# A change to a kernel

A Trainium2 kernel in raw Bass. Each change is traced through the code before it is run; then its result is given, and at the end why.

## The inputs

From the reference program:

~~~python
D_MODEL = 2048
BATCH = 1
SEQ = 256
DEPTH = 1
N_MIXERS = 2
N_META = 16
CONV_WIDTH = 31
HEAD_DIM = 64
N_HEADS = D_MODEL // HEAD_DIM
N_KV_HEADS = N_HEADS // 8
GROUP = N_HEADS // N_KV_HEADS
WINDOW = 128
BLOCK = 128
N_BUCKETS = 32
MAX_DISTANCE = 128
D_FF = ((8 * D_MODEL + 3 * 256 - 1) // (3 * 256)) * 256
QKV_WIDTH = (N_HEADS + 2 * N_KV_HEADS) * HEAD_DIM
RMS_EPS = 1e-6
LN_EPS = 1e-5
NEG_INF = -1e30
CHUNK = 64
FOX_HEADS = 8
FOX_HEAD_DIM = 128
FOX_WIDTH = FOX_HEADS * FOX_HEAD_DIM
Q_BLOCK = 128
FORGET_BIAS_INIT = 3.0
POOL_WINDOWS = (2, 4, 8, 16)
POOL_GROUPS = len(POOL_WINDOWS)
POOL_WIDTH = 1024
POOL_GROUP_DIM = POOL_WIDTH // POOL_GROUPS
N_BRANCHES = 2
IN_SPLITS = (
    FOX_WIDTH,
    2 * FOX_WIDTH,
    3 * FOX_WIDTH,
    3 * FOX_WIDTH + FOX_HEADS,
    3 * FOX_WIDTH + FOX_HEADS + POOL_WIDTH,
)
IN_COLS = 3 * FOX_WIDTH + FOX_HEADS + POOL_WIDTH + N_BRANCHES * D_MODEL
PEER_HEADS = 8
PEER_KEYS = 128
PEER_EXPERTS = PEER_KEYS * PEER_KEYS
def setup_inputs(seed=0):
    out = dict(first_inputs(seed))
    for name, value in second_inputs(seed + 1).items():
        if name != "x":
            out[name + "_2"] = value
    return out
def setup_inputs(seed=0):
    import zlib
    import numpy as np
    out = dict(_drawn_inputs(seed))
    spreads = {}
    factors = {'norm_ffn_post': 3.568,
     'norm1_g_2': 5.072,
     'q_norm_g_2': 8.0,
     'k_norm_g_2': 22.011,
     'pool_scale_2': 17.574,
     'norm2_g_2': 30.344}
    for name, (base, spread) in spreads.items():
        noise = np.random.default_rng([zlib.crc32(name.encode()), seed]).standard_normal(out[name].shape)
        drawn = base * np.exp(spread * noise) if base else spread * noise
        out[name] = jnp.asarray(drawn.astype(out[name].dtype))
    for name, factor in factors.items():
        out[name] = (out[name] * factor).astype(out[name].dtype)
    return out
~~~

## The kernel

This version passes the check below. Parts that the changes do not touch are left out, as marked.

~~~python
from contextlib import ExitStack, contextmanager
import numpy as np
import concourse.bass as bass
from concourse import mybir
D = 2048
T, META = 256, 16
TT = T // 128
KT = D // 128
L = META + T
FF = 5632
TAPS = 31
HEADS, HD = 8, 128
POOL_W = 1024
POOL_WINDOWS = (2, 4, 8, 16)
PADP = 16
PH, TOPK, NKEYS = 8, 16, 128
SLOTS = PH * TOPK
DENSE = 32
RMS_EPS, LN_EPS = 1e-6, 1e-5
# ... lines 20 to 26 left out
COL = {}
for _name, _n in COLUMNS:
    COL[_name] = sum(n for _, n in COLUMNS[:len(COL)])
NCOLS = sum(n for _, n in COLUMNS)
# ... lines 31 to 33 left out
def per_round(**signals):
    full, empty = signals.pop("full", {}), signals.pop("empty", {})
    out = dict(signals)
    out.update({f"full{b}": k for b, k in full.items()})
    out.update({f"empty{b}": k for b, k in empty.items()})
    if "used" in out:
        out["split"] = out["hi"] = out["used"]
        out["quad"] = out["used"] // 4
    return out
def each(banks, k=1):
    return {b: k for b in banks}
PER_ROUND = {
# ... lines 46 to 52 stand in the diff
    "qk": per_round(used=4, full=each((0, 1, 2)), empty=each(range(4))),
    "forget": per_round(z_step=2, z_ln=1, logf=1, full=each((6, 7)), empty=each((6, 7))),
    "qknorm": per_round(qsq=1, root=1, qkn=1, full=each((6, 7)), empty=each((6, 7))),
    "v": per_round(used=4, full={4: 1}, empty=each((4, 5))),
    "cum": per_round(lfb=1, full={6: 1}, empty={6: 1}),
    "score": per_round(full=each(range(4)), empty=each(range(4))),
    "softmax": per_round(negmax=1, exp=1, prob=2),
# ... lines 60 to 99 left out
class Counts:
    def __init__(self):
        self.base, self.low = {}, {}
    def after(self, key, k):
        base = self.base.get(key, 0)
        assert isinstance(base, int) or self.low.get(key, 0) + k > 0, (key, k)
        return base + k
    @contextmanager
    def rounds(self, engine, stage, times=1, **own):
        per = {**PER_ROUND[stage], **own}
        start, low = dict(self.base), dict(self.low)
        if times == 1:
            yield 0
            start, low = self.base, self.low
        else:
            with engine.Fori(0, times) as i:
                self.base = {**start, **{key: start.get(key, 0) + i * k for key, k in per.items()}}
                yield i
        self.base = {**start, **{key: start.get(key, 0) + times * k for key, k in per.items()}}
        self.low = {**low, **{key: low.get(key, 0) + times * k for key, k in per.items()}}
    def past(self, stage, times=1):
        for key, k in PER_ROUND[stage].items():
            self.base[key] = self.base.get(key, 0) + times * k
            self.low[key] = self.low.get(key, 0) + times * k
def wait(engine, semaphore, value):
    if not (isinstance(value, int) and value <= 0):
        engine.wait_ge(semaphore, value)
def two_layers(nc, stream, dense_u, columns, x, meta, b_out, g_mix_post, g_ffn_post, g_norm2, w_forget,
# ... lines 128 to 130 left out
    K = 1024
    at = (nc.sbuf_base + 63) // 64 * 64
    names = set()
    def place(name, shape, offset, dt=f32):
        assert name not in names
        names.add(name)
        return nc.alloc_sbuf_tensor_at(name, shape, dt, offset=offset)
    def keep(name, shape, dt=f32):
        nonlocal at
        t = place(name, shape, at, dt)
        at += (int(np.prod(shape[1:])) * 4 + 63) // 64 * 64
        return t
    before_cols = at
    cols = keep("s_cols", [128, NCOLS])
# ... lines 145 to 147 left out
    ones = keep("s_ones", [128, 128])
    tri_ones = keep("s_tri_ones", [128, 2 * 128])
    causal = keep("s_causal", [128, 128])
    before_group = at
    group_sb = keep("s_group_w", [128, 4, 2, 256])
    before_wf = at
    wf_raw = keep("s_wf_raw", [128, KT, HEADS])
# ... lines 155 to 161 stand in the diff
    den = keep("s_den", [128, TT * HEADS])
    inv_count = keep("s_inv_count", [128, 16])
    inv_count_i = keep("s_inv_count_i", [128, 16], mybir.dt.int32)
    xres = keep("s_xres", [128, TT, D])
    ring0 = at
    raw = [keep(f"s_raw{i}", [128, 2048]) for i in range(4)]
    w_hi = [keep(f"s_w_hi{i}", [128, 2048], f32r) for i in range(2)]
    w_lo = [keep(f"s_w_lo{i}", [128, 2048], f32r) for i in range(2)]
    a_hi = keep("s_a_hi", [128, KT, L], f32r)
    a_lo = keep("s_a_lo", [128, KT, L], f32r)
    S = at
    a_f = place("s_a_f", [128, KT, L], S - 2 * ((KT * L * 4 + 63) // 64 * 64))
    xs = place("s_xs", [128, TT, D], S + 16 * K)
    xs0 = place("s_xs0", [128, TT, D], S + 0)
    meta_sb = place("s_meta", [META, D], S + 16 * K)
    cvg = place("s_cvg", [128, 4, TAPS - 1 + L], S + 0)
    cacc = place("s_cacc", [128, 2, T], S + 5 * K)
    sig = place("s_sig", [128, 4, L], S + 9 * K)
    cvo = place("s_cvo", [128, KT, T], S + 16 * K)
# ... lines 181 to 186 stand in the diff
    yrow = place("s_yrow", [128, TT, D], S + 0)
    gained = place("s_gained", [128, TT, D], S + 32 * K)
    sg = place("s_sg", [128, 2, T], S + 32 * K)
    hf = place("s_hf", [128, 4, T], S + 34 * K)
    h_hi = place("s_h_hi", [128, 4, T], S + 38 * K, f32r)
    h_lo = place("s_h_lo", [128, 4, T], S + 42 * K, f32r)
    qk = place("s_qk", [128, 2 * HEADS, T], S + 0)
    vrow = place("s_vrow", [128, TT, HEADS * HD], S + 16 * K)
    pin = place("s_pin", [128, 8, PADP + T], S + 24 * K)
# ... lines 196 to 216 left out
    NU, NV, NW, NH, BATCH, LAG = 4, 8, 4, 4, 4, 4
    ROUTES, GROUPS = TT * PH, TOPK // BATCH
# ... lines 219 to 267 left out
    with ExitStack() as ctx:
        bank = [ctx.enter_context(nc.psum_tensor(f"bank{b}", [128, 512], f32)) for b in range(8)]
        def sem(name):
            return ctx.enter_context(nc.semaphore(name))
        raw_loaded = [sem(f"raw_loaded{i}") for i in range(4)]
        hi_ready = sem("hi_ready")
        split_ready = sem("split_ready")
        xs_late_ready = sem("xs_late_ready")
        panel_used = sem("panel_used")
        bank_full = [sem(f"bank_full{b}") for b in range(8)]
        bank_empty = [sem(f"bank_empty{b}") for b in range(8)]
        dve_passed = sem("dve_passed")
        dve_step = sem("dve_step")
# ... lines 281 to 284 left out
        const_ready, stat_clear = sem("const_ready"), sem("stat_clear")
        evac_hi = sem("evac_hi")
        ssq_ready = sem("ssq_ready")
        ms_ready = sem("ms_ready")
        root_ready = sem("root_ready")
        rstd_ready = sem("rstd_ready")
# ... lines 291 to 298 stand in the diff
        hhi_ready, hlo_ready = sem("hhi_ready"), sem("hlo_ready")
        wfhi_ready, wflo_ready = sem("wfhi_ready"), sem("wflo_ready")
        counts_ready = sem("counts_ready")
        z_step, z_ln, logf_ready = sem("z_step"), sem("z_ln"), sem("logf_ready")
        qsq_ready, qkn_ready = sem("qsq_ready"), sem("qkn_ready")
# ... lines 304 to 324 left out
        def _(sp):
# ... lines 326 to 328 left out
            sp.dma_start(cols[:, :], columns).then_inc(cols_loaded, 16)
            for s in range(4):
                sp.dma_start(raw[s][:, :], stream[s]).then_inc(raw_loaded[s], 16)
            panels = stream.rearrange("(q s) p n -> q s p n", s=4)
            with sp.Fori(1, NPANELS // 4) as q:
                for s in range(4):
                    sp.wait_ge(panel_used, q * 4 + (s - 4 + 1 + 1))
                    sp.dma_start(raw[s][:, :], panels[bass.ds(q, 1), s].rearrange("a p n -> (a p) n"))\
                        .then_inc(raw_loaded[s], 16)
            for d in range(2 * DENSE):
                if d == DENSE:
                    sp.wait_ge(panel_used, NPANELS + 1 + DENSE)
                    sp.dma_start(xn_late[:, :], put_by[0]).then_inc(xn_back, 16)
                    sp.dma_start(xres_late[:, :], put_by[1]).then_inc(xres_back, 16)
                sp.wait_ge(panel_used, NPANELS + 1 + d + 1 - (2 if d >= 2 else 4))
                src = dense_u[d] if d < DENSE else expert_v[(d - DENSE) * NKEYS:(d - DENSE + 1) * NKEYS, :]
                sp.dma_start(raw[d % 2][:, :], src).then_inc(raw_loaded[d % 2], 16)
            for t in range(TT):
                for c in range(4):
                    sp.wait_ge(out_ready, 4 * t + c + 1)
                    part = slice(c * 512, (c + 1) * 512)
                    sp.dma_start(out[t * 128:(t + 1) * 128, part], out_row[:, t, part]).then_inc(stored, 16)
            sp.wait_ge(stored, 16 * 4 * TT)
        @block.gpsimd
        def _(pool):
            n = Counts()
            pool.memset(ident[:, :], 0.0).then_inc(pool_step, 1)
            pool.memset(ones[:, :], 1.0).then_inc(pool_step, 1)
# ... lines 357 to 359 left out
            pool.memset(a_lo[:, :, T:L].bitcast(f32), 0.0).then_inc(pool_step, 1)
# ... lines 361 to 372 left out
            pool.dma_start(group_sb[:, :, :, :], group_w).then_inc(small_loaded, 16)
            def step(ins):
                ins.then_inc(pool_step, 1)
                n.base["pool_step"] += 1
# ... lines 377 to 383 stand in the diff
            link(pool.memset(pin[:, :, 0:PADP], 0.0))
            for g, w in enumerate(POOL_WINDOWS):
                src, s = pin[:, 2 * g:2 * g + 2, :], 1
                own = src
                for k in range(g + 1):
                    dst = (win_a, win_b)[k % 2][:, :, :]
                    low = 2 * s - 1
                    link(pool.tensor_tensor(dst[:, :, low:], src[:, :, low:], src[:, :, low - s:PADP + T - s], ALU.add))
                    src, s = dst, 2 * s
                early = slice(PADP, PADP + w - 1)
                late = slice(PADP + w - 1, PADP + T)
                some = mixed[:, 2 * g:2 * g + 2, :]
                step(pool.tensor_scalar(some[:, :, w - 1:], src[:, :, late], 1.0 / w, None, ALU.mult))
# ... lines 397 to 403 stand in the diff
            pool.wait_ge(xn_ready, TT)
            pool.dma_start(put_by[0], xn[:, 1, :]).then_inc(late_stored, 16)
            pool.dma_start(put_by[1], xres[:, 1, :]).then_inc(late_stored, 16)
            pool.wait_ge(panel_used, NPANELS + 1)
            def gather_u(k):
# ... lines 409 to 412 left out
                wait(pool, dot_ready, k + 1 - NU)
# ... lines 414 to 416 left out
            def gather_v(k):
# ... lines 418 to 425 left out
                wait(pool, v_used, (k - NV) // 4 + 1)
# ... lines 427 to 435 left out
        def _(act):
            n = Counts()
            def col(name, k):
                return cols[:, COL[name] + k:COL[name] + k + 1]
            def split_hi(c):
                s = (c + 1) % 4
                act.wait_ge(raw_loaded[s], n.after("quad", (c + 1) // 4 + 1) * 16)
                act.wait_ge(panel_used, n.after("used", c))
                act.activation(w_hi[s % 2][:, :], raw[s][:, :], ACT.Copy).then_inc(hi_ready, 1)
            def sums_of_squares(src, junk, ready=None):
                for t in range(TT):
                    if ready:
                        act.wait_ge(ready[0], n.after(ready[1], t + 1))
                    ins = act.activation(junk[:, t, :], src[:, t, :], ACT.Square, accum_out=stat[:, t:t + 1])
                ins.then_inc(ssq_ready, 1)
            def root(k, width=TT):
                act.wait_ge(ms_ready, n.after("ms", k))
                act.activation(stat[:, 4:4 + width], stat[:, 4:4 + width], ACT.Sqrt).then_inc(root_ready, 1)
# ... lines 454 to 466 left out
            with n.rounds(act, "norm0"):
                act.wait_ge(stat_clear, 1)
# ... lines 469 to 477 left out
                act.wait_ge(rstd_ready, n.after("rstd", 1))
                act.activation(xs0[:, 0, :], xres[:, 0, :], ACT.Copy, scale=stat[:, 4:5]).then_inc(xs_ready, 1)
                act.activation(meta_sb[:, :], meta_sb[:, :], ACT.Copy, scale=stat[0:META, 6:7]).then_inc(xs_ready, 1)
                act.wait_ge(cols_loaded, 16)
                for t, b in ACT_BANKS:
                    act.wait_ge(bank_full[4 * t + b], n.after(f"full{4 * t + b}", 1))
                    for q in range(4):
                        k = 4 * b + q
# ... lines 486 to 515 stand in the diff
                root(1)
                sums_of_squares(xres, xs, (res_ready, "res"))
                root(2)
                act.wait_ge(rstd_ready, n.after("rstd", 1))
                for t in range(TT):
                    act.activation(xs[:, t, :], xres[:, t, :], ACT.Copy, scale=stat[:, 4 + t:5 + t])\
# ... lines 522 to 525 left out
            with n.rounds(act, "ffn", FF // 512):
                for blk in range(2):
# ... lines 528 to 530 left out
                    for j in range(2):
# ... lines 532 to 535 left out
                        else:
                            act.wait_ge(panel_used, n.after("used", c0 + 2))
# ... lines 538 to 540 left out
                    for j in range(2):
                        b = c0 + 2 + j
                        act.wait_ge(bank_empty[b], n.after(f"empty{b}", 1))
                        act.activation(h_hi[:, 2 * blk + j, :], hf[:, 2 * blk + j, :], ACT.Copy).then_inc(hhi_ready, 1)
# ... lines 545 to 548 left out
            def copies_out(i, dst, offset):
                for j in range(4):
                    if j < 3:
                        act.wait_ge(bank_full[j], n.after(f"full{j}", 1))
                    else:
                        act.wait_ge(panel_used, n.after("used", 4))
                    act.activation(dst[:, bass.ds(i * 4 + j, 1), offset:offset + T].rearrange("p a t -> p (a t)"),
                                   bank[j][:, 0:T], ACT.Copy).then_inc(bank_empty[j], 1)
            act.wait_ge(small_loaded, 48)
            act.activation(wf_hi[:, :, :], wf_raw[:, :, :], ACT.Copy).then_inc(wfhi_ready, 1)
# ... lines 559 to 563 left out
            def log_sigmoid():
                with n.rounds(act, "forget"):
# ... lines 566 to 568 left out
                    act.activation(fg[:, 1, :], fg[:, 1, :], ACT.Exp, scale=-1.0).then_inc(z_step, 1)
                    act.wait_ge(z_step, n.after("z_step", 2))
                    act.activation(fg[:, 2, :], fg[:, 1, :], ACT.Ln, bias=1.0).then_inc(z_ln, 1)
            def head_norm(g, c):
                with n.rounds(act, "qknorm"):
                    act.wait_ge(bank_empty[3], heads_stored)
                    wait(act, qkn_ready, n.after("qkn", 0))
                    act.activation(qsq[:, :, :], qk[:, 4 * g:4 * g + 4, :], ACT.Square).then_inc(qsq_ready, 1)
                    split_hi(c)
                    act.wait_ge(bank_empty[7], n.after("empty7", 1))
                    act.activation(qrs[:, :, :], qrs[:, :, :], ACT.Sqrt).then_inc(root_ready, 1)
# ... lines 580 to 715 left out
            def spreads(g):
                act.wait_ge(hid_ready, g + 1)
                wait(act, v_used, g + 1 - NW)
                for s in range(4):
                    for q in range(4):
                        own = slice(q * Q, (q + 1) * Q)
                        ins = act.activation(spread[g % NW][s * Q:(s + 1) * Q, q, :], ident[own, own], ACT.Copy,
                                             scale=hid[g % NH][own, s:s + 1])
# ... lines 724 to 734 left out
            def one_keys(f):
# ... lines 736 to 738 left out
                wait(act, one_key_used, f - 1)
                for token in range(4 * f, 4 * f + 4):
                    ins = act.activation(one_key[:, token % 8 * NKEYS:(token % 8 + 1) * NKEYS], iota_f[:, :], ACT.Abs, scale=-1.0,
                                         bias=slots_t[t][:, SLOTS + token % 128:SLOTS + token % 128 + 1])
                ins.then_inc(distance_ready, 1)
                four = one_key[:, f % 2 * 4 * NKEYS:(f % 2 + 1) * 4 * NKEYS]
                act.wait_ge(distance_ready, f + 1)
                act.activation(four, four, ACT.Relu, scale=-1.0, bias=1.0).then_inc(one_key_ready, 1)
# ... lines 747 to 764 left out
        def _(dve):
            n = Counts()
            def col(name, k):
                return cols[:, COL[name] + k:COL[name] + k + 1]
            def step(ins):
                ins.then_inc(dve_step, 1)
                n.base["dve_step"] = n.base.get("dve_step", 0) + 1
            def settled(back=0):
                dve.wait_ge(dve_step, n.base["dve_step"] - back)
            def link(ins):
                step(ins)
                settled()
            def split_lo(c):
                s = (c + 1) % 4
                dve.wait_ge(hi_ready, n.after("hi", c + 1))
                dve.tensor_tensor(w_lo[s % 2][:, :], raw[s][:, :], w_hi[s % 2][:, :].bitcast(f32), ALU.subtract)\
                    .then_inc(split_ready, 1)
# ... lines 782 to 785 left out
            def inverse(k, width=TT):
                dve.wait_ge(root_ready, n.after("root", k))
                dve.reciprocal(stat[:, 4:4 + width], stat[:, 4:4 + width]).then_inc(rstd_ready, 1)
            def transposed_lo(gain, offset):
                for t in range(TT):
                    for b in range(4):
                        dve.wait_ge(evac_hi, n.after("evac", 4 * t + b + 1))
                        if not gain:
                            four = slice(4 * b, 4 * b + 4), slice(t * 128, (t + 1) * 128)
                            dve.tensor_tensor(a_lo[:, *four], four_tiles(4 * t + b), a_hi[:, *four].bitcast(f32), ALU.subtract)\
                                .then_inc(bank_empty[4 * t + b], 1)
                            continue
                        for q in range(4):
                            k = 4 * b + q
                            where = slice(offset + t * 128, offset + (t + 1) * 128)
                            ins = dve.scalar_tensor_tensor(
# ... lines 802 to 808 stand in the diff
            with n.rounds(dve, "norm0"):
                mean_square(1, 3)
                inverse(1, 3)
                dve.wait_ge(rstd_ready, n.after("rstd", 1))
                dve.tensor_scalar(xs0[:, 1, :], xres[:, 1, :], stat[:, 5:6], None, ALU.mult).then_inc(xs_late_ready, 1)
# ... lines 814 to 819 left out
                dve.wait_ge(panel_used, n.after("used", 1))
                gains = cols[:, COL["g_mix"]:COL["g_mix"] + KT].unsqueeze(2).to_broadcast([128, KT, META])
                dve.tensor_tensor(a_f[:, :, 0:META], bank[0][:, 0:KT * META].rearrange("p (k m) -> p k m", k=KT), gains,
                                  ALU.mult).then_inc(bank_empty[0], 1)
                link(dve.memset(cvg[:, :, 0:TAPS - 1], 0.0))
# ... lines 825 to 888 stand in the diff
                    step(dve.tensor_tensor(gained[:, t, :], yrow[:, t, :], row[:, :], ALU.mult))
                dve.wait_ge(root_ready, n.after("root", 1))
                link(dve.reciprocal(stat[:, 4:4 + TT], stat[:, 4:4 + TT]))
                for t in range(TT):
                    dve.scalar_tensor_tensor(xres[:, t, :], gained[:, t, :], stat[:, 4 + t:5 + t], xres[:, t, :],
                                             ALU.mult, ALU.add).then_inc(res_ready, 1)
# ... lines 895 to 901 left out
            with n.rounds(dve, "ffn", FF // 512):
                for blk in range(2):
# ... lines 904 to 906 left out
                    for j in range(2):
# ... lines 908 to 911 left out
                        else:
                            dve.wait_ge(panel_used, n.after("used", c0 + 4))
                        dve.tensor_tensor(hf[:, f, :], sg[:, j, :], bank[b][:, 0:T], ALU.mult).then_inc(bank_empty[b], 1)
                        dve.wait_ge(hhi_ready, n.after("hhi", f + 1))
                        dve.tensor_tensor(h_lo[:, f, :], hf[:, f, :], h_hi[:, f, :].bitcast(f32), ALU.subtract).then_inc(hlo_ready, 1)
                for c in range(8, 12):
                    split_lo(c)
                for b in range(8):
                    t, c = (1, b) if b < 4 else (0, b - 4)
                    if b == 7:
                        dve.wait_ge(panel_used, n.after("used", 12))
# ... lines 923 to 925 left out
                    dve.tensor_tensor(dst, dst, bank[b][:, :], ALU.add).then_inc(bank_empty[b], 1)
# ... lines 927 to 929 left out
            dve.tensor_tensor(wf_lo[:, :, :], wf_raw[:, :, :], wf_hi[:, :, :].bitcast(f32), ALU.subtract).then_inc(wflo_ready, 1)
# ... lines 931 to 933 left out
            def log_sigmoid():
                with n.rounds(dve, "forget"):
# ... lines 936 to 947 left out
                    dve.tensor_tensor(fg[:, 5, :], fg[:, 3, :], fg[:, 2, :], ALU.subtract).then_inc(logf_ready, 1)
            def head_norm(g, c):
                with n.rounds(dve, "qknorm"):
                    wait(dve, qkn_ready, n.after("qkn", 0))
# ... lines 952 to 958 left out
                    four = qk[:, 4 * g:4 * g + 4, :]
# ... lines 960 to 1116 left out
            def best_keys(th, half):
                keys_of = slice(half * NKEYS, (half + 1) * NKEYS)
                part = slice(half * TOPK, (half + 1) * TOPK)
# ... lines 1120 to 1127 left out
            def pairs_experts(th):
# ... lines 1129 to 1134 left out
                for half in range(2):
                    part = slice(half * TOPK, (half + 1) * TOPK)
# ... lines 1137 to 1159 left out
            def dot(k):
# ... lines 1161 to 1166 left out
                dve.tensor_tensor_reduce(out=product_out[:, :], in0=u_slot[k % NU][:, :], in1=xn_late[:, :] if t else xn[:, 0, :],
                                         scale=1.0, scalar=0.0, op0=ALU.mult, op1=ALU.add,
                                         accum_out=adot[g % NH][:, s:s + 1]).then_inc(dot_ready, 1)
            def one_keys_2(m):
# ... lines 1171 to 1174 left out
                first = 8 * m % 128
# ... lines 1176 to 1180 left out
            def gated(group):
# ... lines 1182 to 1186 left out
                some = ha[:, :, 16 * group:16 * (group + 1)]
# ... lines 1188 to 1213 left out
            for half in range(2):
                some = slice(half * 8, (half + 1) * 8)
# ... lines 1216 to 1250 left out
        def _(pe):
            n = Counts()
            def into(b, k):
                wait(pe, bank_empty[b], n.after(f"empty{b}", k))
            def panel(c):
                pe.wait_ge(split_ready, n.after("split", c))
# ... lines 1257 to 1261 left out
            def transposes(src, ready, key):
                for t in range(TT):
                    pe.wait_ge(ready, n.after(key, t + 1))
# ... lines 1265 to 1270 left out
            def feature_major(banks, tokens, c0, panels, kper, k, only=None, ready=None):
                width = len(banks) * 128
                for c in only or range(panels):
                    s = panel(c0 + c)
                    for j, b in enumerate(banks):
                        for kk in range(kper):
                            kt = c * kper + kk
                            if kt == 0:
                                into(b, k)
                            if ready and j == 0 and kt % 4 == 0:
                                pe.wait_ge(bank_empty[4 + kt // 4], ready[kt // 4])
                            where = slice(kk * width + j * 128, kk * width + (j + 1) * 128)
                            right = tokens(kt)
                            ins = product(bank[b][:, 0:right[0].shape[-1]], (w_hi[s][:, where], w_lo[s][:, where]), right,
                                          kt == 0, kt == panels * kper - 1)
                        if j == len(banks) - 1:
                            ins.then_inc(panel_used, 1)
                        elif c == panels - 1:
# ... lines 1289 to 1302 stand in the diff
                        if t == TT - 1:
                            ins.then_inc(panel_used, 1)
                        elif c == 3:
                            ins.then_inc(bank_full[b], 1)
            def tokens(k):
                return a_hi[:, k, 0:T], a_lo[:, k, 0:T]
            pe.wait_ge(const_ready, 3)
            with n.rounds(pe, "norm0"):
                for t, ready in ((0, xs_ready), (1, xs_late_ready)):
                    pe.wait_ge(ready, 1)
# ... lines 1313 to 1316 left out
                        ins.then_inc(bank_full[4 * t + b], 1)
                pe.wait_ge(xs_ready, n.after("xs", 2))
                into(0, 1)
                for k in range(KT):
                    ins = pe.transpose(bank[0][:, k * META:(k + 1) * META], meta_sb[:, k * 128:(k + 1) * 128], ident[0:META, 0:META])
# ... lines 1322 to 1328 stand in the diff
                    for k in range(KT):
# ... lines 1330 to 1350 stand in the diff
            with n.rounds(pe, "ffn", FF // 512):
                for blk in range(2):
                    feature_major((4 * blk, 4 * blk + 1), tokens, 4 * blk, 2, 8, 0, ready=None if blk else ready)
                    feature_major((4 * blk + 2, 4 * blk + 3), tokens, 4 * blk + 2, 2, 8, 0)
                for f in range(4):
# ... lines 1356 to 1367 left out
                    ins.then_inc(panel_used, 1)
            with n.rounds(pe, "post"):
                transposes(xs, xs_ready, "xs")
            ready = [n.after(f"empty{b}", 0) for b in range(4, 8)]
# ... lines 1372 to 1398 left out
            def cumulative():
                with n.rounds(pe, "cum"):
                    pe.wait_ge(logf_ready, 1)
                    into(6, 0)
                    first, second = fg[:, 5, 0:HEADS], fg[:, 5, HEADS:2 * HEADS]
# ... lines 1404 to 1473 left out
            with n.rounds(pe, "merge", 3):
                with n.rounds(pe, "gates_0"):
                    first_four(0, 1, 2, 3)
                with n.rounds(pe, "gates_1"):
                    gates_1()
                with n.rounds(pe, "branches"):
# ... lines 1480 to 1486 stand in the diff
            def key_scores(two):
                with n.rounds(pe, "keys_6" if two % 2 else "keys_4"):
                    for t in range(TT):
                        b = 4 + (2 * two + t) % 4
                        into(b, 0)
# ... lines 1492 to 1505 left out
            def residual(t):
                for c in range(4):
                    part = slice(c * 512, (c + 1) * 512)
                    ins = pe.matmul(bank[4 * t + c][:, :], ident[:, :], xres_late[:, part] if t else xres[:, 0, part], start=True, stop=False)
                return ins
            def dense_u_panel(d):
# ... lines 1512 to 1515 left out
                pe.wait_ge(raw_loaded[d % 2], (NPANELS // 4 + d // 2 + 1) * 16)
                for k in range(KT):
                    ins = pe.matmul(bank[b][:, 0:T], raw[d % 2][:, k * 128:(k + 1) * 128], xnt[:, k, 0:T], start=k == 0, stop=k == KT - 1)
                ins.then_inc(panel_used, 1)
            def dense_v_panel(d):
                pe.wait_ge(raw_loaded[d % 2], (NPANELS // 4 + (DENSE + d) // 2 + 1) * 16)
# ... lines 1522 to 1527 left out
                ins.then_inc(panel_used, 1)
# ... lines 1529 to 1545 left out
            def adds(g):
                t, last = g // (PH * GROUPS), g == ROUTES * GROUPS - 1
# ... lines 1548 to 1587 left out
def laid_out(a):
# ... lines 1589 to 1596 left out
    w_in = a["conv_w_in"][0].reshape(KT, 128, 2, KT, 128).transpose(3, 2, 1, 0, 4)
    first = w_in.reshape(-1, 128, 2048)
    gate_up = np.stack([narrow(a["ffn_w_gate"][0]), narrow(a["ffn_w_up"][0])], 1)
    ffn = np.concatenate([gate_up.reshape(FF // 512, 8, 128, 2048), a["ffn_w_down"][0].reshape(FF // 512, 4, 128, 2048)], 1)
# ... lines 1601 to 1641 left out
~~~

## The check

Each version is built for the chip and then run in the instruction-level simulator with its race detector on. The run must end, and the outputs must be finite and agree with the reference within bounds. A version can fail by a data race, a semaphore race, a deadlock, NaN or inf, wrong values, a read of memory that it has not written, or a refusal by the build. The simulator fills memory that was never written with NaN and refuses most reads of bytes that still belong to an earlier tile.

## Change 1, to the kernel above

~~~diff
--- before.py
+++ after.py
@@ -46,7 +46,8 @@
     "norm0": dict(per_round(ssq=1, ms=1, root=1, rstd=1, xs=2, full=each(BANKS8),
                             empty={**each(BANKS8), 0: 2}), used=1),
     "w_in": dict(per_round(used=8, conv=4, empty=each(BANKS8)), split=0, hi=0),
-    "ln": per_round(split=1, hi=1, dev=4, dev_sq=4, root=1, ln=4, silu=KT // 4, silu_hi=4, act=4, full=each((0, 1)), empty=each((0, 1))),
+    "unsplit": per_round(split=-1, hi=-1),
+    "ln": per_round(root=1, ln=7, silu=7, silu_hi=2, act=2, full=each((0, 1)), empty=each((0, 1))),
     "w_out": per_round(used=4, full={0: 1}, empty=each((0, 1))),
     "post": per_round(ssq=2, ms=2, root=2, rstd=1, xs=TT, res=TT, evac=8, full=each(BANKS8), empty=each(BANKS8)),
     "ffn": per_round(used=12, hhi=4, hlo=4, full={**each((0, 2, 4, 6), 2), **each((1, 3, 5))}, empty=each(BANKS8, 2)),
@@ -155,7 +156,7 @@
     wf_hi = keep("s_wf_hi", [128, KT, HEADS], f32r)
     wf_lo = keep("s_wf_lo", [128, KT, HEADS], f32r)
     fb = keep("s_forget_bias", [128, HEADS])
-    stat = keep("s_stat", [128, 8])
+    stat = keep("s_stat", [128, 16])
     fg = keep("s_forget", [128, 6, TT * HEADS])
     cq = keep("s_cq", [128, TT * HEADS])
     negmax = keep("s_negmax", [128, TT * HEADS])
@@ -181,6 +182,8 @@
     sq = place("s_sq", [128, KT, T], S + 32 * K)
     mean = place("s_mean", [128, T], S + 48 * K)
     rstd = place("s_rstd", [128, T], S + 49 * K)
+    shift = place("s_shift", [128, T], S + 74 * K)
+    mean_sq = place("s_mean_sq", [128, T], S + 75 * K)
     bout_row = place("s_bout_row", [128, D], S + 50 * K)
     gmix_row = place("s_gmix_row", [128, D], S + 58 * K)
     gffn_row = place("s_gffn_row", [128, D], S + 66 * K)
@@ -291,8 +294,7 @@
         xs_ready = sem("xs_ready")
         res_ready = sem("res_ready")
         conv_ready = sem("conv_ready")
-        dev_ready = sem("dev_ready")
-        dev_sq_ready = sem("dev_sq_ready")
+        sample_full, shift_ready, square_ready = sem("sample_full"), sem("shift_ready"), sem("square_ready")
         ln_ready = sem("ln_ready")
         silu_ready, silu_hi = sem("silu_ready"), sem("silu_hi")
         act_ready = sem("act_ready")
@@ -377,7 +379,7 @@
             def link(ins):
                 step(ins)
                 pool.wait_ge(pool_step, n.base["pool_step"])
-            for stage, times in (("norm0", 1), ("w_in", 4), ("ln", 1), ("w_out", 4), ("post", 2), ("ffn", FF // 512), ("qk", 4), ("forget", 1), ("pin", 2)):
+            for stage, times in (("norm0", 1), ("w_in", 4), ("unsplit", 1), ("ln", 1), ("w_out", 4), ("post", 2), ("ffn", FF // 512), ("qk", 4), ("forget", 1), ("pin", 2)):
                 n.past(stage, times)
             pool.wait_ge(counts_ready, 1)
             pool.wait_ge(bank_empty[3], n.after("empty3", 0))
@@ -397,7 +399,7 @@
                 link(pool.tensor_tensor(some[:, :, 0:w - 1], src[:, :, early],
                                         inv_count[:, 0:w - 1].unsqueeze(1).to_broadcast([128, 2, w - 1]), ALU.mult))
                 pool.tensor_tensor(some, some, own[:, :, PADP:], ALU.subtract).then_inc(mixed_ready, 1)
-            pool.wait_ge(act_ready, 4 + 4)
+            pool.wait_ge(act_ready, 2 + 4)
             pool.dma_start(g2_row[:, :], g_norm2.partition_broadcast(128)).then_inc(late_loaded, 16)
             pool.dma_start(keys_sb[:, :, :], keys).then_inc(late_loaded, 16)
             pool.iota(iota_i[:, :], pattern=[[1, NKEYS]], base=0, channel_multiplier=0).then_inc(iota_ready, 1)
@@ -486,30 +488,49 @@
                         ins = act.activation(a_f[:, k, META + t * 128:META + (t + 1) * 128],
                                              bank[4 * t + b][:, q * 128:(q + 1) * 128], ACT.Copy, scale=col("g_mix", k))
                     ins.then_inc(bank_empty[4 * t + b], 1)
-            with n.rounds(act, "w_in", 4) as i:
+            def gate_sigmoid(i, j):
+                wait(act, bank_empty[2 * j], n.after(f"empty{2 * j}", 0))
+                act.wait_ge(panel_used, n.after("used", 2 * j + 2))
+                bias = cols[:, bass.ds(i * 4 + (COL["b_g"] + j), 1)] if not isinstance(i, int) else col("b_g", 4 * i + j)
+                act.activation(sig[:, j, :], bank[2 * j + 1][:, 0:L], ACT.Sigmoid, bias=bias).then_inc(bank_empty[2 * j + 1], 1)
+            with n.rounds(act, "w_in") as _:
                 for j in range(4):
-                    wait(act, bank_empty[2 * j], n.after(f"empty{2 * j}", 0))
-                    act.wait_ge(panel_used, n.after("used", 2 * j + 2))
-                    act.activation(sig[:, j, :], bank[2 * j + 1][:, 0:L], ACT.Sigmoid,
-                                   bias=cols[:, bass.ds(i * 4 + (COL["b_g"] + j), 1)]).then_inc(bank_empty[2 * j + 1], 1)
-            split_hi(-1)
+                    gate_sigmoid(0, j)
+            act.wait_ge(sample_full, 1)
+            act.activation(shift[:, :], bank[2][:, 0:T], ACT.Copy, scale=1.0 / 256).then_inc(shift_ready, 1)
+            with n.rounds(act, "w_in", 3) as i:
+                for j in range(4):
+                    gate_sigmoid(i + 1, j)
+            def conv_squared(first, last):
+                act.wait_ge(conv_ready, last)
+                act.activation(sq[:, first:last, :], cvo[:, first:last, :], ACT.Square).then_inc(square_ready, 1)
+            for g in range(3):
+                conv_squared(4 * g, 4 * g + 4)
+            for k in range(12, 15):
+                conv_squared(k, k + 1)
+            for s in (2, 3):
+                act.wait_ge(raw_loaded[s], n.after("quad", 1) * 16)
+                act.activation(w_hi[s % 2][:, :], raw[s][:, :], ACT.Copy).then_inc(hi_ready, 1)
+            act.activation(stat[:, 10:11], stat[:, 10:11], ACT.Sqrt)
+            conv_squared(15, 16)
+            n.past("unsplit")
             with n.rounds(act, "ln"):
-                for g in range(4):
-                    act.wait_ge(dev_ready, n.after("dev", g + 1))
-                    act.activation(sq[:, 4 * g:4 * g + 4, :], cvo[:, 4 * g:4 * g + 4, :], ACT.Square)\
-                        .then_inc(dev_sq_ready, 1)
                 act.wait_ge(bank_empty[1], n.after("empty1", 1))
-                act.activation(rstd[:, :], rstd[:, :], ACT.Sqrt).then_inc(root_ready, 1)
-                for g in range(4):
-                    act.wait_ge(ln_ready, n.after("ln", g + 1))
-                    for k in range(4 * g, 4 * g + 4):
+                act.activation(rstd[:, :], rstd[:, :], ACT.Sqrt, bias=stat[:, 9:10]).then_inc(root_ready, 1)
+                for m in range(7):
+                    some = slice(m, m + 1) if m < 4 else slice(4 * (m - 3), 4 * (m - 2))
+                    act.wait_ge(ln_ready, n.after("ln", m + 1))
+                    for k in range(some.start, some.stop):
                         ins = act.activation(sq[:, k, :], cvo[:, k, :], ACT.Silu, scale=col("ln_g", k), bias=col("ln_b", k))
                     ins.then_inc(silu_ready, 1)
-                    act.wait_ge(silu_ready, n.after("silu", g + 1))
-                    act.activation(a_hi[:, 4 * g:4 * g + 4, 0:T], sq[:, 4 * g:4 * g + 4, :], ACT.Copy).then_inc(silu_hi, 1)
-            with n.rounds(act, "w_out", 4):
-                for c in range(4):
-                    split_hi(c)
+                    if m > 4:
+                        act.wait_ge(silu_ready, n.after("silu", m + 1))
+                        act.activation(a_hi[:, some, 0:T], sq[:, some, :], ACT.Copy).then_inc(silu_hi, 1)
+            for i in range(4):
+                with n.rounds(act, "w_out"):
+                    for c in range(4):
+                        if 4 * i + c > 2:
+                            split_hi(c)
             def post(last_bank, gain):
                 act.wait_ge(bank_empty[last_bank], n.after(f"empty{last_bank}", 0))
                 sums_of_squares(yrow, xs)
@@ -802,7 +823,10 @@
                                 a_lo[:, k, where], bank[4 * t + b][:, q * 128:(q + 1) * 128],
                                 col(gain, k), a_hi[:, k, where].bitcast(f32), ALU.mult, ALU.subtract)
                         ins.then_inc(bank_empty[4 * t + b], 1)
-            dve.memset(stat[:, :], 1.0).then_inc(stat_clear, 1)
+            dve.memset(stat[:, 8:9], RMS_EPS)
+            dve.memset(stat[:, 9:10], LN_EPS)
+            dve.memset(stat[:, 10:11], 1.0)
+            dve.memset(stat[:, 0:8], 1.0).then_inc(stat_clear, 1)
             dve.wait_ge(const_ready, 3)
             link(dve.tensor_copy(inv_count[:, :], inv_count_i[:, :]))
             dve.reciprocal(inv_count[:, :], inv_count[:, :]).then_inc(counts_ready, 1)
@@ -825,64 +849,89 @@
             def glu(i, j):
                 dve.wait_ge(panel_used, n.after("used", 2 * j + 2))
                 dve.wait_ge(bank_empty[2 * j + 1], n.after(f"empty{2 * j + 1}", 1))
-                dve.scalar_tensor_tensor(cvg[:, j, TAPS - 1:], bank[2 * j][:, 0:L],
-                                         cols[:, bass.ds(i * 4 + (COL["b_a"] + j), 1)], sig[:, j, :],
+                dve.scalar_tensor_tensor(cvg[:, j, TAPS - 1:], bank[2 * j][:, 0:L], feature("b_a", i, j, 1, 0), sig[:, j, :],
                                          ALU.add, ALU.mult).then_inc(bank_empty[2 * j], 1)
+            def feature(name, i, j, per, k):
+                first = COL[name] + j * per + k
+                return cols[:, first + 4 * per * i:first + 4 * per * i + 1] if isinstance(i, int) else cols[:, bass.ds(i * (4 * per) + first, 1)]
             def conv(i, j):
                 dve.wait_ge(bank_empty[2 * j], n.after(f"empty{2 * j}", 1))
+                shifted = not isinstance(i, int)
                 for tap in range(TAPS):
-                    w = cols[:, bass.ds(i * (4 * TAPS) + (COL["w_dw"] + j * TAPS + tap), 1)]
+                    w = feature("w_dw", i, j, TAPS, tap)
                     u = cvg[:, j, META + tap:META + tap + T]
                     acc = cacc[:, tap % 2, :]
                     if tap == 0:
-                        step(dve.tensor_scalar(acc, u, w, cols[:, bass.ds(i * 4 + (COL["b_dw"] + j), 1)], ALU.mult, ALU.add))
+                        step(dve.tensor_scalar(acc, u, w, feature("b_dw", i, j, 1, 0), ALU.mult, ALU.add))
                         continue
                     if tap == 1:
-                        step(dve.tensor_scalar(acc, u, w, None, ALU.mult))
+                        step(dve.scalar_tensor_tensor(acc, u, w, shift[:, :], ALU.mult, ALU.subtract) if shifted else
+                             dve.tensor_scalar(acc, u, w, None, ALU.mult))
                         continue
                     settled(1)
                     step(dve.scalar_tensor_tensor(acc, u, w, acc, ALU.mult, ALU.add))
                 settled()
-                dve.tensor_tensor(cvo[:, bass.ds(i * 4 + j, 1), :].rearrange("p a t -> p (a t)"), cacc[:, 0, :], cacc[:, 1, :],
-                                  ALU.add).then_inc(conv_ready, 1)
+                tile = cvo[:, bass.ds(i * 4 + j, 1), :].rearrange("p a t -> p (a t)") if shifted else cvo[:, 4 * i + j, :]
+                dve.tensor_tensor(tile, cacc[:, 0, :], cacc[:, 1, :], ALU.add).then_inc(conv_ready, 1)
                 dve.wait_ge(conv_ready, n.after("conv", j + 1))
-            with n.rounds(dve, "w_in", 4, dve_step=4 * TAPS) as i:
+            def centred(some, by):
+                these = cvo[:, some, :]
+                step(dve.tensor_tensor(these, these, by[:, :].unsqueeze(1).to_broadcast([128, some.stop - some.start, T]), ALU.subtract))
+            with n.rounds(dve, "w_in") as _:
                 for j in range(4):
-                    glu(i, j)
-                    conv(i, j)
-            dve.wait_ge(hi_ready, 1)
-            dve.tensor_tensor(w_lo[0][:, :], raw[0][:, :], w_hi[0][:, :].bitcast(f32), ALU.subtract).then_inc(split_ready, 1)
+                    glu(0, j)
+                    conv(0, j)
+            dve.wait_ge(shift_ready, 1)
+            centred(slice(0, 4), shift)
+            with n.rounds(dve, "w_in", 3, dve_step=4 * TAPS) as i:
+                for j in range(4):
+                    glu(i + 1, j)
+                    conv(i + 1, j)
+            n.past("unsplit")
+            def scaled(some):
+                these = cvo[:, some, :]
+                dve.tensor_tensor(these, these, rstd[:, :].unsqueeze(1).to_broadcast([128, some.stop - some.start, T]), ALU.mult)\
+                    .then_inc(ln_ready, 1)
+            def silu_lo(g):
+                some = slice(4 * g, 4 * g + 4)
+                dve.wait_ge(silu_hi, n.after("silu_hi", g - 1))
+                dve.tensor_tensor(a_lo[:, some, 0:T], sq[:, some, :], a_hi[:, some, 0:T].bitcast(f32), ALU.subtract).then_inc(act_ready, 1)
             with n.rounds(dve, "ln"):
                 dve.wait_ge(bank_full[0], n.after("full0", 1))
                 dve.tensor_scalar(mean[:, :], bank[0][:, 0:T], 1.0 / D, None, ALU.mult).then_inc(bank_empty[0], 1)
                 dve.wait_ge(bank_empty[0], n.after("empty0", 1))
-                for g in range(4):
-                    four = cvo[:, 4 * g:4 * g + 4, :]
-                    dve.tensor_tensor(four, four, mean[:, :].unsqueeze(1).to_broadcast([128, 4, T]), ALU.subtract)\
-                        .then_inc(dev_ready, 1)
+                link(dve.tensor_tensor(mean_sq[:, :], mean[:, :], mean[:, :], ALU.mult))
                 dve.wait_ge(bank_full[1], n.after("full1", 1))
-                dve.tensor_scalar(rstd[:, :], bank[1][:, 0:T], 1.0 / D, LN_EPS, ALU.mult, ALU.add).then_inc(bank_empty[1], 1)
+                dve.scalar_tensor_tensor(rstd[:, :], bank[1][:, 0:T], 1.0 / D, mean_sq[:, :], ALU.mult, ALU.subtract)\
+                    .then_inc(bank_empty[1], 1)
+                centred(slice(0, 2), mean)
                 dve.wait_ge(root_ready, n.after("root", 1))
                 link(dve.reciprocal(rstd[:, :], rstd[:, :]))
-                for g in range(4):
-                    four = cvo[:, 4 * g:4 * g + 4, :]
-                    dve.tensor_tensor(four, four, rstd[:, :].unsqueeze(1).to_broadcast([128, 4, T]), ALU.mult)\
-                        .then_inc(ln_ready, 1)
-                for g in range(4):
-                    dve.wait_ge(silu_hi, n.after("silu_hi", g + 1))
-                    dve.tensor_tensor(a_lo[:, 4 * g:4 * g + 4, 0:T], sq[:, 4 * g:4 * g + 4, :],
-                                      a_hi[:, 4 * g:4 * g + 4, 0:T].bitcast(f32), ALU.subtract).then_inc(act_ready, 1)
+                for k in range(4):
+                    if k == 2:
+                        centred(slice(2, 4), mean)
+                        settled()
+                    scaled(slice(k, k + 1))
+                for g in range(1, 4):
+                    centred(slice(4 * g, 4 * g + 4), mean)
+                    settled()
+                    scaled(slice(4 * g, 4 * g + 4))
+                    if g > 1:
+                        split_lo(g - 1)
+                        silu_lo(g)
             dve.wait_ge(rows_loaded, 48)
-            with n.rounds(dve, "w_out", 4) as i:
-                for c in range(4):
-                    split_lo(c)
-                for t in range(TT):
-                    if t == 0:
-                        dve.wait_ge(bank_full[0], n.after("full0", 1))
-                    else:
-                        dve.wait_ge(panel_used, n.after("used", 4))
-                    dve.tensor_tensor(yrow[:, t, bass.ds(i * 512, 512)], bank[t][:, :], bout_row[:, bass.ds(i * 512, 512)],
-                                      ALU.add).then_inc(bank_empty[t], 1)
+            for i in range(4):
+                with n.rounds(dve, "w_out"):
+                    for c in range(4):
+                        if 4 * i + c > 2:
+                            split_lo(c)
+                    for t in range(TT):
+                        if t == 0:
+                            dve.wait_ge(bank_full[0], n.after("full0", 1))
+                        else:
+                            dve.wait_ge(panel_used, n.after("used", 4))
+                        part = slice(i * 512, (i + 1) * 512)
+                        dve.tensor_tensor(yrow[:, t, part], bank[t][:, :], bout_row[:, part], ALU.add).then_inc(bank_empty[t], 1)
             def post(row, gain):
                 mean_square(1)
                 for t in range(TT):
@@ -1289,14 +1338,14 @@
                             ins.then_inc(bank_full[b], 1)
             def token_major(banks, only=range(4), ready=None):
                 for c in only:
-                    if ready:
-                        ready(c)
                     s = panel(c)
                     for t, b in enumerate(banks):
                         for kk in range(4):
                             kt = c * 4 + kk
                             if kt == 0:
                                 into(b, 0)
+                            if ready and t == 0:
+                                ready(c, kk)
                             tile, where = slice(t * 128, (t + 1) * 128), slice(kk * 512, (kk + 1) * 512)
                             ins = product(bank[b][:, :], (a_hi[:, kt, tile], a_lo[:, kt, tile]),
                                           (w_hi[s][:, where], w_lo[s][:, where]), kt == 0, kt == KT - 1)
@@ -1322,7 +1371,7 @@
                 ins.then_inc(panel_used, 1)
             for b in range(8):
                 into(b, 0)
-            with n.rounds(pe, "w_in", 4):
+            def w_in_panels():
                 for c in range(8):
                     pe.wait_ge(raw_loaded[c % 4], n.after("quad", c // 4 + 1) * 16)
                     into(c, 0)
@@ -1330,21 +1379,50 @@
                         ins = pe.matmul(bank[c][:, 0:L], raw[c % 4][:, k * 128:(k + 1) * 128], a_f[:, k, :],
                                         start=k == 0, stop=k == KT - 1)
                     ins.then_inc(panel_used, 1)
+            with n.rounds(pe, "w_in"):
+                w_in_panels()
+            into(2, 0)
+            pe.wait_ge(conv_ready, 2)
+            for k in range(2):
+                ins = pe.matmul(bank[2][:, 0:T], ones[:, :], cvo[:, k, :], start=k == 0, stop=k == 1)
+            ins.then_inc(sample_full, 1)
+            pe.wait_ge(shift_ready, 1)
+            with n.rounds(pe, "w_in", 3):
+                w_in_panels()
+            n.past("unsplit")
             with n.rounds(pe, "ln"):
                 into(0, 0)
+                into(1, 0)
                 for k in range(KT):
                     if k in (0, KT - 1):
                         pe.wait_ge(conv_ready, KT - (k == 0))
-                    ins = pe.matmul(bank[0][:, 0:T], ones[:, :], cvo[:, k, :], start=k == 0, stop=k == KT - 1)
-                ins.then_inc(bank_full[0], 1)
-                into(1, 0)
-                for k in range(KT):
-                    if k % 4 == 0:
-                        pe.wait_ge(dev_sq_ready, n.after("dev_sq", k // 4 + 1))
-                    ins = pe.matmul(bank[1][:, 0:T], ones[:, :], sq[:, k, :], start=k == 0, stop=k == KT - 1)
-                ins.then_inc(bank_full[1], 1)
-            with n.rounds(pe, "w_out", 4):
-                token_major((0, 1), ready=lambda c: pe.wait_ge(act_ready, c + 1))
+                    total = pe.matmul(bank[0][:, 0:T], ones[:, :], cvo[:, k, :], start=k == 0, stop=k == KT - 1)
+                    if k == KT - 2:
+                        for k2 in range(KT - 1):
+                            if k2 % 4 == 0 or k2 > 12:
+                                pe.wait_ge(square_ready, k2 // 4 + 1 if k2 < 12 else k2 - 8)
+                            pe.matmul(bank[1][:, 0:T], ones[:, :], sq[:, k2, :], start=k2 == 0, stop=False)
+                total.then_inc(bank_full[0], 1)
+                pe.wait_ge(square_ready, 7)
+                pe.matmul(bank[1][:, 0:T], ones[:, :], sq[:, KT - 1, :], start=False, stop=True).then_inc(bank_full[1], 1)
+            def plain_panels():
+                for c in range(2):
+                    pe.wait_ge(raw_loaded[c], n.after("quad", 1) * 16)
+                    for t, b in enumerate((0, 1)):
+                        for kk in range(4):
+                            kt = c * 4 + kk
+                            if kt == 0:
+                                into(b, 0)
+                            if t == 0 and kt < 5:
+                                pe.wait_ge(silu_ready, kt + 1)
+                            ins = pe.matmul(bank[b][:, :], sq[:, kt, t * 128:(t + 1) * 128], raw[c][:, kk * 512:(kk + 1) * 512],
+                                            start=kt == 0, stop=False)
+                    ins.then_inc(panel_used, 1)
+            with n.rounds(pe, "w_out"):
+                plain_panels()
+                token_major((0, 1), only=(2, 3), ready=lambda c, kk: kk or pe.wait_ge(act_ready, c - 1))
+            with n.rounds(pe, "w_out", 3):
+                token_major((0, 1))
             with n.rounds(pe, "post"):
                 transposes(xs, xs_ready, "xs")
             ready = [n.after(f"empty{b}", 0) for b in range(4, 8)]
@@ -1480,7 +1558,7 @@
                     branches()
             n.past("merged")
             with n.rounds(pe, "w_out_2", 4):
-                token_major((0, 1), ready=lambda c: pe.wait_ge(act_ready, 4 + c + 1))
+                token_major((0, 1), ready=lambda c, kk: kk or pe.wait_ge(act_ready, 2 + c + 1))
             with n.rounds(pe, "post_2"):
                 transposes(xn, xn_ready, "xn")
             ready = [n.after(f"empty{b}", 0) for b in range(4, 8)]
~~~

### Trace

1. Hunks in order.
 - PER_ROUND: `"unsplit"` with split=-1 and hi=-1; `"ln"` becomes ln=7, silu=7, silu_hi=2, act=2, with no dev keys.
 - `stat` grows to 16 columns; `shift` and `mean_sq` are placed at S+74K and S+75K.
 - Semaphores dev_ready and dev_sq_ready go; sample_full, shift_ready and square_ready come.
 - Pool: stage list gains unsplit; act_ready wait becomes 2+4.
 - ACT: w_in peeled into 1+3 rounds, shift from bank 2, early squares, explicit splits of raw[2] and raw[3], seven silu pieces, `a_hi` only for m > 4, w_out unrolled.
 - DVE: three eps/one memsets, shifted conv, `centred`, `scaled`, `silu_lo`, w_out unrolled.
 - PE: `ready(c, kk)`, sample matmul into bank 2, banks 0 and 1 interleaved in ln, `plain_panels`, then w_out for 3 rounds; w_out_2 waits 2+c+1.

2. Space and placement. `stat` goes from 32 to 64 bytes, both padded to 64, so S does not move. gffn_row ends at S+74K, so the two new 1 KiB tiles follow it. Lines 196 to 216 and COLUMNS are left out, so neither the total nor later overlays can be formed.

3. Are stat[:, 9:10] and stat[:, 10:11] written before ACT reads them? The memsets precede `dve.memset(stat[:, 0:8], 1.0).then_inc(stat_clear, 1)`, and ACT does `act.wait_ge(stat_clear, 1)` in norm0. The Trainium skill's PSUM page states that the VectorE queue is strict FIFO, so the earlier memsets come before that completion. The Sqrt on column 10 touches nothing else.

4. Sample and bank 2. PE's `into(2, 0)` after round 0 waits for glu(0,1), and `conv_ready` 2 covers cvo[:, 0:2]. The matmul increments sample_full; ACT reads bank 2 and increments shift_ready; PE waits for that before the next panels. DVE waits shift_ready 1 before `centred(slice(0, 4), shift)`, so PE's reads of cvo are over. ACT has already issued all four round-0 sigmoids, so no cycle forms.

5. Steps in the Fori. Each conv makes 31 steps, four make 124, equal to `dve_step=4 * TAPS`; `centred` is one step outside it. Tap 1 gives u·w − shift in rounds 1 to 3, and round 0 is shifted afterwards, so all 16 tiles carry the same shift.

6. Does `conv_squared(0, 4)`, waiting only on conv_ready 4, read cvo before centring? It follows every gate_sigmoid. The last round's j=0 waits for bank_empty[0] from glu in round 2, which DVE runs after convs whose `settled` counts include the centring step. Ordered.

7. Squares. ACT increments 3 for groups, 3 for k=12..14, 1 for k=15. PE waits 1, 2, 3 at k2=0, 4, 8, then 4, 5, 6 at 12, 13, 14, then 7. The two accumulation groups lie in different banks. DVE's mean centring follows `bank_full[1]`, hence all reads of cvo and of the squares.

8. Variance. `link` settles mean_sq; rstd = bank1/D − mean_sq; ACT adds LN_EPS through the bias and takes the root after bank_empty[1]; DVE inverts after root_ready. `centred(0:2)` is settled by the reciprocal's link before `scaled(0)`. The ln_ready count is 4+3=7, and ACT's m=0..6 waits 1..7.

9. Split counts. Bases become −1. ACT's explicit loop splits panels 2 and 3 (hi 1, 2); `split_lo(1)` waits −1+2=1 and `split_lo(2)` waits 2. The next is c=3 of i=0, panel 4, waiting 3. The total is 2+13=15 = −1+16, so ffn's base agrees. raw_loaded for slots 2 and 3 waits 9·16, the ninth load, which SP issues once panel_used reaches 32 and 33. No deadlock.

10. w_out round 0. plain_panels takes kt 0..7 straight from `sq` and raw[0], raw[1], waiting silu_ready 1, 2, 3, 4, 5 at kt=0..4; m=4 covers tiles 4 to 7. Then `token_major((0, 1), only=(2, 3), ...)` takes kt 8..15 from a_hi and a_lo, waiting act_ready 1 and 2. ACT writes a_hi only under `if m > 4`: m=5 gives tiles 8..11, m=6 gives 12..15. `silu_lo` runs for g=2 and 3. Round 0 has everything it reads.

11. w_out rounds 1 to 3: which activations do they read? `with n.rounds(pe, "w_out", 3): token_major((0, 1))` uses the default `only=range(4)`. With c=0, kk=0, kt=0, it multiplies `(a_hi[:, kt, tile], a_lo[:, kt, tile])`; c=1, kk=3 gives kt=7. Each round makes another 512 output columns (`part = slice(i * 512, (i + 1) * 512)`) over all 16 K tiles, so tiles 0..7 are needed again. Who wrote a_hi[:, 0:8, 0:T] and a_lo[:, 0:8, 0:T]? The removed code did, for g in range(4). The new ACT w_out loop only calls split_hi, which writes w_hi; the new DVE loop only calls split_lo and evacuates. Nothing shown writes these halves.

12. What lies there? a_f starts at S − 2·17408, exactly a_hi's start, and is 17408 bytes, exactly a_hi's size. So a_hi[:, 0:8] holds the old w_in input, finite but wrong. a_lo lies past a_f; the only earlier printed write is `pool.memset(a_lo[:, :, T:L]...)`, which leaves columns 0:T. Norm0's printed evacuation goes to a_f, and transposed_lo fills a_lo only in later stages. Some norm0 and constant lines are left out, but w_in reads a_f and raw alone, so no use of a_lo there is visible. PE therefore reads never-written a_lo bytes at round 1, c=0, on any schedule. `product` takes both halves, and the fill is NaN, which would pass into yrow columns 512 onward if the read were not refused.

13. Remaining counts. Pool's 2+4 and PE's 2+c+1 match act=2. The `ready` call moved after `panel(c)` adds no cycle. Semaphores: two removed, three added.

14. Weighing. Steps 3 to 10 close. Step 11 is certain: three of four w_out rounds use unsplit tiles 0..7. It is met first as a read of a_lo that nothing wrote; the NaN, and the stale a_hi giving wrong values, would come after it. The forecast is failure by an unwritten read.

Verdict before the run: it reads memory that it has not written, or goes out of bounds (chance of passing: 4 in 100).

### Result

The version read memory that it had not written, or went out of bounds.

~~~text
RuntimeError: Attempt to read data for sbuf tensor s_a_hi_75 (id: 32) accessed memory that's potentially conflicting with
  - s_a_f_77 (line 138, 
~~~

## Trying a fix

Steps 11 and 12 found this fault. The message, cut after "line 138,", names the read tile s_a_hi_75 and the conflicting s_a_f_77: tiles 0 to 7 of `a_hi` still belong to `a_f`. A repair must fill them, and the same `a_lo` tiles, before round 1.

~~~diff
--- before.py
+++ after.py
@@ -527,4 +527,5 @@
                         act.wait_ge(silu_ready, n.after("silu", m + 1))
                         act.activation(a_hi[:, some, 0:T], sq[:, some, :], ACT.Copy).then_inc(silu_hi, 1)
+            act.activation(a_hi[:, 0:8, 0:T], sq[:, 0:8, :], ACT.Copy)
             for i in range(4):
                 with n.rounds(act, "w_out"):
@@ -926,4 +927,6 @@
                         if 4 * i + c > 2:
                             split_lo(c)
+                    if i == 0:
+                        dve.tensor_tensor(a_lo[:, 0:8, 0:T], sq[:, 0:8, :], a_hi[:, 0:8, 0:T].bitcast(f32), ALU.subtract)
                     for t in range(TT):
                         if t == 0:
~~~

The copy follows the silu_ready wait for 7 and precedes the third hi_ready increment, which `split_lo(3)` awaits before the subtraction. Bank evacuation comes after that, and PE's `into(0, 0)` in round 1 waits for it, so both halves are ordered without new counts. `sq` survives, since `yrow` ends at S+16K. The risks are a detector that demands a semaphore on each write, or a second fault hidden in left-out lines. Chance of passing: 85 in 100.

The patched version passed the check.

The run confirms that both halves of tiles 0 to 7 now exist before round 1 and that the reused counters order them for the detector; the patched version was not run on a chip. It cures the fault. The message names only the two tensors; that the bytes are those of tiles 0 to 7, read from round 1 on, is taken from the code. The two added instructions were not tested apart. The passing run asks for no other change.

## Why change 1 failed

The rule is the check's own: it refuses most reads of bytes that still belong to an earlier tile. Before the change, the `for g in range(4)` loops copied all sixteen tiles into `a_hi` and subtracted all sixteen into `a_lo` ahead of every w_out round.

By the code a chip would be harmed (not run): three quarters of the output columns would use old w_in inputs.

The trace in hindsight. Step 11 decided it, with step 12's address sum.

Step 14 is false: "met first as a read of a_lo that nothing wrote". The first refusal was the read of `a_hi`, over `a_f`'s bytes.

The NaN path through `a_lo` in step 12 was never reached and is not run. It also assumed the inside of `product` and the left-out norm0 lines. The patched version does not have the `a_lo` gap, because one subtraction on DVE in round 0 fills tiles 0 to 7. The counts in steps 5, 7, 8 and 9 recompute correctly.

To carry over. When a first round of a loop is peeled to read its operand from another buffer, check that the remaining rounds, which read the usual buffer over the full range, still have a writer for every tile. Then look up which earlier tile's bytes lie under it.
